# A change to a kernel

A Trainium2 kernel in Tile for eight cores. Each change is traced through the code before it is run; then its result is given, and at the end why.

## The inputs

From the reference program:

~~~python
D_MODEL = 2048
BATCH = 1
SEQ = 512
DEPTH = 1
SGU_WIDTH = D_MODEL // 2
SGU_CHUNK = 128
SGU_GROUPS = 8
SGU_GROUP_DIM = SGU_WIDTH // SGU_GROUPS
HY_WIDTH = D_MODEL // 2
HY_ORDER = 2
HY_SHORT = 3
HY_EMB = 33
HY_BANDS = (HY_EMB - 1) // 2
HY_FILTER_HIDDEN = 64
HY_DIRS = 2
HY_DECAY_TARGET = 1e-2
HY_FAST_DECAY = 0.3
HY_SLOW_DECAY = 1.5
HY_FILTER_INIT_SCALE = 0.05
N_BRANCHES = 2
D_FF = 4 * D_MODEL
IN_WIDTH = 2 * SGU_WIDTH + (HY_ORDER + 1) * HY_WIDTH + N_BRANCHES * D_MODEL
N_MOD = 6
DEEPNORM_ALPHA = (2.0 * DEPTH) ** 0.25
DEEPNORM_BETA = (8.0 * DEPTH) ** -0.25
LN_EPS = 1e-5
kernel_name = "hybrid_gmlp_hyena_deepnorm_adaln_block"
~~~

The reference program's inputs, by name, type and shape, before any split over the cores:

~~~text
x: bfloat16 [1, 512, 2048]
c: bfloat16 [1, 2048]
w_ada: bfloat16 [1, 2048, 12288]
b_ada: bfloat16 [1, 12288]
w_in: bfloat16 [1, 2048, 9216]
b_in: bfloat16 [1, 9216]
sgu_ln_g: bfloat16 [1, 1024]
sgu_ln_b: bfloat16 [1, 1024]
sgu_w: bfloat16 [1, 8, 128, 128]
sgu_b: bfloat16 [1, 8, 128]
hy_conv_w: bfloat16 [1, 3, 3072]
hy_conv_b: bfloat16 [1, 3072]
hy_w1: bfloat16 [1, 33, 64]
hy_b1: bfloat16 [1, 64]
hy_w2: bfloat16 [1, 64, 64]
hy_b2: bfloat16 [1, 64]
hy_freq: bfloat16 [1, 64]
hy_w3: bfloat16 [1, 64, 4096]
hy_skip: bfloat16 [1, 2, 1024]
w_branch_a: bfloat16 [1, 1024, 2048]
w_branch_b: bfloat16 [1, 1024, 2048]
w_o: bfloat16 [1, 2048, 2048]
b_o: bfloat16 [1, 2048]
ln1_g: bfloat16 [1, 2048]
ln1_b: bfloat16 [1, 2048]
w_m1: bfloat16 [1, 2048, 8192]
b_m1: bfloat16 [1, 8192]
w_m2: bfloat16 [1, 8192, 2048]
b_m2: bfloat16 [1, 2048]
ln2_g: bfloat16 [1, 2048]
ln2_b: bfloat16 [1, 2048]
~~~

## The kernel

This version passes the check below. Parts that the changes do not touch are left out, as marked.

~~~python
import math
from contextlib import contextmanager
import ml_dtypes
import numpy as np
import concourse.bass as bass
import concourse.tile as tile
from concourse import mybir
BF = mybir.dt.bfloat16
F32 = mybir.dt.float32
ACT = mybir.ActivationFunctionType
ALU = mybir.AluOpType
AX = mybir.AxisListType
GROUPS = [list(range(8))]
AXES = ("core_a", "core_b", "hbm")
L = 512
ALPHA = 2.0 ** 0.25
EPS = 1e-5
MAGIC = 1.5 * 2.0 ** 23
def input_shard_spec():
    return {
        "x": (None, AXES, None),
        "c": (None, AXES),
# ... lines 23 to 39 left out
def _split3(a):
    a = a.astype(np.float32)
    hi = a.astype(ml_dtypes.bfloat16)
    r = a - hi.astype(np.float32)
    mid = r.astype(ml_dtypes.bfloat16)
    lo = (r - mid.astype(np.float32)).astype(ml_dtypes.bfloat16)
    return hi, mid, lo
def _tiles(m):
    return np.ascontiguousarray(m.reshape(-1, 128, m.shape[1]).transpose(1, 0, 2))
# ... lines 49 to 75 left out
def kernel(tc, ins, outs):
    nc = tc.nc
    class Ordered:
        def __init__(self, eng, names):
            self.eng, self.names = eng, names
        def __getattr__(self, n):
            f = getattr(self.eng, n)
            if n not in self.names:
                return f
            return lambda *a, **k: tc.keep_in_program_order(f(*a, **k))
# ... lines 86 to 90 left out
    K = {n: nc.inline_tensor(a, name="const_" + n) for n, a in _constants().items()}
    I = {n: a for n, a in ins.items()}
    out = outs[0]
    dma = Ordered(nc.sync, ("dma_start",)).dma_start
    with tc.sbuf_pool(name="sb", bufs=1) as sb, tc.psum_pool(name="ps", bufs=1) as pp:
        def T(shape, dt=F32, name=None, tag=None):
            return sb.tile(list(shape), dt, name=name, tag=tag or name)
        def acc(name):
            return pp.tile([128, 512], F32, name=name, tag="acc", bufs=3)
        def ch(name):
            return pp.tile([128, 512], F32, name=name, tag="ch", bufs=3)
        turn = [0]
        def any_acc(name):
            turn[0] += 1
            return (acc, ch)[turn[0] % 2](name)
        def sm(name, shape=(128, 512), dt=F32):
            return pp.tile(list(shape), dt, name=name, tag="sm", bufs=2)
        def pinned(ins):
            seen = nc.cur_bb.bb.instructions
            at = next(i for i in range(len(seen) - 1, -1, -1) if seen[i] is ins)
            prev = next((i for i in reversed(seen[:at]) if i.engine == ins.engine), None)
            if prev is not None:
                tc.add_manual_dep(ins, prev.name, mybir.DependencyInfo(mybir.DependencyClass.NoSync, mybir.DependencyReason.DATA),
                                  reason="program order")
        @contextmanager
        def block(outs_, n, name):
            with tc.collective(replica_groups=GROUPS, shared_outs=outs_, sems=n, stream=name) as cc:
                for sig in cc.barrier_signals:
                    pinned(sig)
                yield cc
        def send(cc, i, dst, src, sync, pat, form="repeat"):
            inc = cc.remote_dma_broadcast_einops(dst, src, remote_sem=cc.sems[i], **{form: pat})
            pinned(cc.last_trigger.ins)
            cc.wait_inc(cc.sems[i], inc, acquire=[sync])
        def xchg(dst, src, pat, name):
            with block([dst], 1, name) as cc:
                send(cc, 0, dst, src, cc.shared_outs[0], pat)
# ... lines 128 to 131 left out
        wav = I["w_ada"][0].rearrange("(j p) c -> p j c", p=128)
        def load_wada1(i):
            dma(out=wada1[:, :, i * 1024:(i + 1) * 1024], in_=wav[:, :, i * 1024:(i + 1) * 1024])
# ... lines 135 to 138 left out
        dma(out=xt[:, 0:1024], in_=I["x"][0][:, 0:1024])
# ... lines 140 to 164 left out
        KS = [2 * r + j for j in range(2) for r in range(8)]
        def load_win(k):
            dma(out=win[:, k], in_=w5[k * 128:(k + 1) * 128, 2:5, bass.ds(pid * 128, 128)])
        def load_gate(g, a, z):
            dma(out=wgt[:, g, a:z, :], in_=w4[:, g, a:z, bass.ds(pid * 256, 256)])
        def load_uv(g, a, z):
            dma(out=wuv[:, g, a:z, :], in_=wz[:, g, a:z, bass.ds(pid * 128, 128)])
# ... lines 172 to 179 left out
        def xk(k):
            return xall[k // 4].rearrange("p r (k t) -> p k r t", t=64)[:, k % 4]
        def xf(k):
            return ct[:, k * 512:(k + 1) * 512]
        wo = ct[:, 8320:12416].rearrange("p (k c) -> p k c", c=256)
# ... lines 185 to 195 left out
        def warm(n):
            p = acc("warm")
            for _ in range(n):
                pe.matmul(p[:].rearrange("p (n c) -> p n c", n=4), ones[:], ones[:].unsqueeze(1).to_broadcast([128, 4, 128]), start=True, stop=True)
        def transpose_x(j):
            for k in range(8):
                pe.transpose(pxt[j][:, k * 64:(k + 1) * 64], xt[:, (8 * j + k) * 128:(8 * j + k + 1) * 128], eye[0:64, 0:64])
# ... lines 203 to 208 left out
        pc = pp.tile([128, 2], BF, name="pc", tag="ch", bufs=3)
        pe.transpose(pc[:, 0:2], crow[:], eye[0:2, 0:2])
        csil = T([128, 2], BF, "csil")
# ... lines 212 to 217 left out
        hl = T([64, 2, 512], BF, "hl", tag="q3")
        def sin_layer(p_in, b, nm, mid=None):
            y = T([64, 512], F32, "sy" + nm, tag=f"q{b}")
            v.tensor_scalar(y[:], p_in, fb[:, 2:3], fb[:, b:b + 1], ALU.mult, ALU.add)
            if mid:
                mid()
            n = T([64, 512], F32, "sn" + nm, tag="q2")
            v.tensor_scalar(n[:], y[:], MAGIC, MAGIC, ALU.add, ALU.subtract)
            v.tensor_tensor(y[:], y[:], n[:], ALU.subtract)
            return y
        def first_layer():
            pr0 = pp.tile([128, 4], BF, name="pr0", tag="ch", bufs=3)
            pe.transpose(pr0[0:64, 0:3], rowsf[:], eye[0:3, 0:3])
            col0 = T([64, 3], F32, "col0")
            v.tensor_copy(col0[:], pr0[0:64, 0:3])
            v.tensor_scalar(fb[:, 2:3], col0[:, 2:3], 1.0 / (2 * math.pi), None, ALU.mult)
            v.tensor_scalar(fb[:, 0:2], col0[:, 0:2], fb[:, 2:3], None, ALU.mult)
            p1 = acc("p1")
            for i in range(3):
                pe.matmul(p1[0:64, :], w1[:], feats[:, i, :], start=(i == 0), stop=(i == 2))
            return p1
        def first_sin(p1, mid):
            y1 = sin_layer(p1[0:64, :], 0, "1", mid)
            y1s.append(y1)
        y1s = []
        def second_layer():
            p2 = acc("p2")
            for i in range(2):
                pe.matmul(p2[0:64, :], w2r[:], hl[:, i, :], start=(i == 0), stop=(i == 1))
            return p2
        def modpart(lo, hi, wsl, nm, p=None, mid=None):
            n = hi - lo
            pm = p or any_acc("pm" + nm)
            for q in range(n):
                if mid and q == n // 2:
                    mid()
                for j in range(2):
                    pe.matmul(pm[:, q:q + 1], wsl(j, q), csil[:, j:j + 1], start=(j == 0), stop=(j == 1))
            part = T([128, n], F32, "mpart" + nm)
            s.copy(part[:], pm[:, 0:n])
            return part
        def modsum(al, lo, hi):
            v.tensor_reduce(mods[:, lo:hi], al.rearrange("p r f -> p f r"), AX.X, ALU.add)
            v.tensor_tensor(mods[:, lo:hi], mods[:, lo:hi], badc[:, lo:hi], ALU.add)
        pb = sm("pb", (128, 96), BF)
        badc = T([128, 96], F32, "badc")
        def bias():
            pe.transpose(pb[:], badar[:], eye[0:96, 0:96])
            v.tensor_copy(badc[:], pb[:])
            v.tensor_scalar(badc[:, 16:32], badc[:, 16:32], 1.0, None, ALU.add)
        def mpiece(h, nm, p=None, mid=None):
            return modpart(0, 16, lambda j, q: wada1[:, j, (q // 8 * 16 + 8 * h + q % 8) * 128:(q // 8 * 16 + 8 * h + q % 8 + 1) * 128], nm, p=p, mid=mid)
        mv = mods[:, 0:32].rearrange("p (s h k) -> p h s k", s=2, h=2)
        bav = badc[:, 0:32].rearrange("p (s h k) -> p h s k", s=2, h=2)
        def modsum1(h, al):
            v.tensor_reduce(mv[:, h], al[:].rearrange("p r (s k) -> p s k r", s=2), AX.X, ALU.add)
            v.tensor_tensor(mv[:, h], mv[:, h], bav[:, h], ALU.add)
        def modulate(k):
            v.tensor_scalar(xf(k).rearrange("p (r t) -> p r t", r=8), xk(k), mods[:, 16 + k:17 + k], mods[:, k:k + 1], ALU.mult, ALU.add)
# ... lines 277 to 281 left out
        for k in range(1, 16):
# ... lines 283 to 293 left out
            elif k == 9:
                dma(out=w3[:], in_=I["hy_w3"][0].rearrange("h (g c) -> h g c", c=1024)[:, :, bass.ds(pid * 128, 128)])
                dma(out=wind[:], in_=K["win"][bass.ds(pid, 1), :, :, :].rearrange("o p n c -> (o p) n c"))
                dma(out=skr[:], in_=I["hy_skip"][:, :, :])
            elif k == 10:
                load_gate(0, 12, 16)
            elif k == 11:
                dma(out=kdft, in_=K["kdft"][:, :, :, :, :])
        load_uv(1, 0, 8)
        load_uv(1, 8, 16)
        dma(out=fdft, in_=K["fdft"][:, :, :, :])
        load_uv(0, 0, 8)
        dma(out=idft, in_=K["idft"][:, :, :, :])
        load_uv(0, 8, 16)
        load_gate(1, 0, 8)
        load_gate(1, 8, 16)
        dma(out=wba, in_=I["w_branch_a"][0].rearrange("(k p) c -> p k c", p=128))
        dma(out=wbb, in_=I["w_branch_b"][0].rearrange("(k p) c -> p k c", p=128))
        wada2 = rt[:].rearrange("p (b j c) -> p b j c", b=4, j=2)
        wm1 = rt[:].rearrange("p (b k c) -> p b k c", b=4, k=16)
        l2r = T([128, 3, 256], BF, "l2r")
        def load_ada(a, z):
            for i in range(a, z):
                dma(out=wada2[:, i], in_=wav[:, :, 4096 + i * 2048:6144 + i * 2048])
        w3p = T([64, 2, 2, 128], BF, "w3p", tag="a3")
        def w3_sums():
            v.tensor_tensor(w3p[:, 0], w3[:, 0:2], w3[:, 2:4], ALU.add)
            v.tensor_tensor(w3p[:, 1], w3[:, 0:2], w3[:, 2:4], ALU.subtract)
        def filt(n):
            p = (acc if n == 2 else sm)(f"pg{n}")
            pe.matmul(p[:], h2f[:, n * 128:(n + 1) * 128], w3p[:].rearrange("h a b c -> h (a b c)"), start=True, stop=True)
            v.tensor_tensor(gt[:, n], p[:].rearrange("p (a c) -> p a c", c=128),
                            wind[:, n, :].unsqueeze(1).to_broadcast([128, 4, 128]), ALU.mult)
            if n == 0:
                v.scalar_tensor_tensor(gt[0:1, 0, 0:2, :], skr[:], 1.0 / 512.0, gt[0:1, 0, 0:2, :], ALU.mult, ALU.add)
        pacc = {g: ch(f"pin{g}") for g in (2, 3, 4)}
        pg0 = [acc(f"pgt0{j}") for j in range(2)]
        def inproj(k):
            for g in (2, 3, 4):
                pe.matmul(pacc[g][:], win[:, k, g - 2, :], xf(k), start=(k == 0), stop=(k == 15))
            for j in range(2):
                pe.matmul(pg0[j][:], wgt[:, 0, k, j * 128:(j + 1) * 128], xf(k), start=(k == 0), stop=(k == 15))
        def spectrum(kt):
            ps = [sm(f"psp{kt}{a}") for a in range(2)]
            for a in range(2):
                for ri in range(2):
                    for n in range(2):
                        pe.matmul(ps[a][:, ri * 256:(ri + 1) * 256], kdft[:, ri, a, n, kt * 128:(kt + 1) * 128],
                                  gt[:, 2 * a + n, 2 * ri:2 * ri + 2, :].rearrange("p a c -> p (a c)"), start=(n == 0), stop=(n == 1))
            se = T([128, 512], F32, f"se{kt}", tag="q3")
            s.copy(se[:], ps[0][:])
            for a, op in ((0, ALU.add), (1, ALU.subtract)):
                v.tensor_tensor(spec[:, kt + 2 * a].rearrange("p a b c -> p (a b c)"), se[:], ps[1][:], op)
        small = []
        sgw = T([128, 128], BF, "sgw")
        small.append(lambda: pool.dma_start(out=sgw[:], in_=I["sgu_w"][0, 0]))
        lbrb = T([1, 128], BF, "lbrb")
        small.append(lambda: pool.dma_start(out=lbrb[:], in_=I["sgu_ln_b"][:, :]))
        sbrb = T([1, 128], BF, "sbrb")
        small.append(lambda: pool.dma_start(out=sbrb[:], in_=I["sgu_b"][0]))
        small.append(lambda: pool.dma_start(out=rowsa[0:5, :], in_=bv[0:5120].rearrange("(g c) -> g c", c=1024)[:, bass.ds(pidg * 128, 128)]))
        for t in range(3):
            small.append(lambda t=t: pool.dma_start(out=rowsa[9 + 3 * t:12 + 3 * t, :],
                         in_=I["hy_conv_w"][0, t, :].rearrange("(g c) -> g c", c=1024)[:, bass.ds(pidg * 128, 128)]))
        small.append(lambda: pool.dma_start(out=rowsa[18:21, :], in_=I["hy_conv_b"][0, :].rearrange("(g c) -> g c", c=1024)[:, bass.ds(pidg * 128, 128)]))
        vbr = T([1, 128], BF, "vbr")
        small.append(lambda: pool.dma_start(out=vbr[:], in_=bv[1024:2048][bass.ds(pidg * 128, 128)].unsqueeze(0)))
        for g in range(2):
            small.append(lambda g=g: pool.dma_start(out=rowsa[5 + 2 * g:7 + 2 * g, :],
                         in_=bv[5120 + 2048 * g:7168 + 2048 * g][bass.ds(pidg * 256, 256)].rearrange("(a b) -> a b", b=128)))
        small.append(lambda: pool.dma_start(out=rowsb[0:1, :], in_=I["sgu_ln_g"][:, :]))
        small.append(lambda: pool.dma_start(out=rowsb[1:3, :], in_=I["b_o"][0, :].rearrange("(a b) -> a b", b=128)))
        for j, n in ((24, "ln1_g"), (26, "ln1_b")):
            small.append(lambda j=j, n=n: pool.dma_start(out=rowsb[j - 21:j - 19, :], in_=I[n][0, bass.ds(pidg * 256, 256)].rearrange("(a b) -> a b", b=128)))
        small.append(lambda: pool.dma_start(out=rowsb[7:15, :], in_=I["b_m1"][0, :].rearrange("(a b) -> a b", b=128)))
        lrow = T([32, 128], BF, "lrow")
        for j, n in ((0, "ln1_g"), (16, "ln1_b")):
            small.append(lambda j=j, n=n: pool.dma_start(out=lrow[j:j + 16, :], in_=I[n][0, :].rearrange("(a b) -> a b", b=128)))
        mal = [T([128, 8, 16], F32, f"mal1{h}") for h in range(2)]
        xown = T([128, 8, 2, 64], BF, "xown", tag="st1")
        with block([mal[0][:], mal[1][:]] + xall, 6, "in") as cc:
            send(cc, 1, xall[0], xto[:, 0, 0:256], xall[0], "R p f -> S p R f")
            send(cc, 0, mal[0][:], mpa[:], mal[0][:], "R p f -> S p R f")
            send(cc, 4, xall[1], xto[:, 0, 256:512], xall[1], "R p f -> S p R f")
            def first_tiles():
                modsum1(0, mal[0])
                modulate(0)
                modulate(1)
# ... lines 382 to 384 left out
            s.activation(h1[:], y1s[0][:], ACT.Sin, scale=6.283185)
            s.copy(hl[:, 0, :], h1[:])
            for k in range(2, 8):
                modulate(k)
# ... lines 389 to 391 left out
            transpose_x(1)
            s.copy(xto[:, 1, 0:256], pxt[1][:, 0:256])
            inproj(2)
            inproj(3)
            p2 = second_layer()
            mpb1 = mpiece(1, "b1", sm("pmb1"))
            y2 = sin_layer(p2[0:64, :], 1, "2")
            h2f = T([64, 512], BF, "h2f", tag="a4")
            s.activation(h2f[:], y2[:], ACT.Sin, scale=6.283185)
            send(cc, 2, mal[1][:], mpb1[:], mal[1][:], "R p f -> S p R f")
            send(cc, 3, xall[2], xto[:, 1, 0:256], xall[2], "R p f -> S p R f")
            s.copy(xto[:, 1, 256:512], pxt[1][:, 256:512])
            send(cc, 5, xall[3], xto[:, 1, 256:512], xall[3], "R p f -> S p R f")
            for k in range(4, 8):
                inproj(k)
            modsum1(1, mal[1])
            for k in range(8, 12):
                modulate(k)
            w3_sums()
            for k in range(12, 16):
                modulate(k)
        load_ada(0, 1)
        wsT = T([128, 128], BF, "wsT")
        rsr = T([1, 128], F32, "rsr", tag="vsq")
        lbr = T([1, 128], F32, "lbr")
        cola = T([128, 21], F32, "cola")
        rb = T([128, 128], F32, "rb")
        def sgu_rows(i):
            if i == 0:
                pwt = sm("pwt", (128, 128), BF)
                pe.transpose(pwt[:], sgw[:], eye[:])
                s.copy(wsT[:], pwt[:])
            elif i == 1:
                prs = sm("prs")
                pe.matmul(prs[0:1, 0:128], ones[:, 0:1], wsT[:], start=True, stop=True)
                s.copy(rsr[:], prs[0:1, 0:128])
                s.copy(lbr[:], lbrb[:])
            elif i == 2:
                prb = sm("prb")
                pe.matmul(prb[:, 0:128], lbr[:], rsr[:], start=True, stop=False)
                pe.matmul(prb[:, 0:128], ones[0:1, :], sbrb[:], start=False, stop=True)
                s.copy(rb[:], prb[:, 0:128])
            else:
                pra = sm("pra", (128, 21), BF)
                pe.transpose(pra[:], rowsa[:], eye[0:21, 0:21])
                s.copy(cola[:], pra[:])
        for i in range(8, 16):
            inproj(i)
# ... lines 440 to 461 left out
        def conv_a(g):
            s.activation(zps[g][:, 1:513], pacc[2 + g][:], ACT.Identity, bias=cola[:, 2 + g:3 + g])
            s.activation(c0s[g][:], zps[g][:, 0:512], ACT.Identity, bias=cola[:, 18 + g:19 + g], scale=cola[:, 9 + g:10 + g])
        def conv_v(g):
            zp, c0 = zps[g], c0s[g]
            v.scalar_tensor_tensor(c0[:], zp[:, 1:513], cola[:, 12 + g:13 + g], c0[:], ALU.mult, ALU.add)
            v.scalar_tensor_tensor(zc[:, g, :], zp[:, 2:514], cola[:, 15 + g:16 + g], c0[:], ALU.mult, ALU.add)
        ut = T([128, 4, 128], BF, "ut0", tag="b0")
        x1t = T([128, 4, 128], BF, "x1t", tag="b1")
        def fold(src):
            eo = T([128, 2, 256], BF, f"eo{src}", tag=("b2", "b3")[src])
            v.tensor_tensor(eo[:, 0, :], zc[:, src, 0:256], zc[:, src, 511:255:-1], ALU.add)
            v.tensor_tensor(eo[:, 1, :], zc[:, src, 0:256], zc[:, src, 511:255:-1], ALU.subtract)
            return eo
        def tok_major(src, dst, eo):
            p = sm(f"pzt{src}", (128, 512), BF)
            for n in range(4):
                pe.transpose(p[:, n * 128:(n + 1) * 128], eo[:, n // 2, n % 2 * 128:n % 2 * 128 + 128], eye[:])
            v.tensor_copy(dst[:].rearrange("p n c -> p (n c)"), p[:])
        gates = [[T([128, 512], BF, f"gate{g}{j}") for j in range(2)] for g in range(2)]
        pv = []
        def open_gate(g, j, p):
            s.activation(gates[g][j][:], p[:], ACT.Sigmoid, bias=cola[:, 5 + 2 * g + j:6 + 2 * g + j])
        def gate_steps():
            pv.append(acc("pv"))
            pe.matmul(pv[0][:].rearrange("p (n c) -> p n c", n=4), ones[0:1, :], vbr[:].unsqueeze(1).to_broadcast([1, 4, 128]),
                      start=True, stop=False, skip_group_check=True)
            for k in range(16):
                for n in range(4):
                    pe.matmul(pv[0][:, n * 128:(n + 1) * 128], xf(k)[:, n * 128:(n + 1) * 128], wuv[:, 1, k, :],
                              start=False, stop=(k == 15 and n == 3), skip_group_check=True)
                yield
            p = sm("pu")
            for k in range(16):
                pe.matmul(p[:], wuv[:, 0, k, :], xf(k), start=(k == 0), stop=(k == 15))
# ... lines 497 to 508 left out
        steps = gate_steps()
        def fill(n):
            for _ in range(n):
                next(steps, None)
# ... lines 513 to 517 left out
        uT = T([128, 512], BF, "uT", tag="a0")
        fill(13)
        tok_major(0, ut, eo)
        conv_v(1)
        eo = fold(1)
        fill(3)
        vg = T([128, 4, 128], F32, "vg", tag="q5")
        vst = T([128, 8], F32, "vst")
# ... lines 526 to 533 left out
        with block([vsa[:], xown[:], yall[0], yall[1], mixall[:], malb[:]], 9, "y") as cc:
            send(cc, 0, vsa[:], vst[:], vsa[:], "R p f -> S p R f")
            send(cc, 3, xown[:].rearrange("p r j t -> p r (j t)"),
                 xto[:].rearrange("p h (s q) -> p (h s) q", s=4), xown[:].rearrange("p r j t -> p r (j t)"),
                 "R p S f -> S p R f", "rearrange")
            yfs = [T([128, 4, 128], BF, f"yf{i}", tag=("b3", "a1")[i]) for i in range(2)]
            def forward(o, u):
                pf = [ch(f"pf{o}{i}") for i in range(2)]
                for i in range(2):
                    for kt in range(4):
                        for n in range(2):
                            pe.matmul(pf[i][:, kt * 128:(kt + 1) * 128], fdft[:, i, n, kt * 128:(kt + 1) * 128], u[:, 2 * i + n, :],
                                      start=(n == 0), stop=(n == 1))
                return pf
            def product(o, pf):
                uc = pf[0][:].rearrange("p (k c) -> p k c", c=128)
                us = pf[1][:].rearrange("p (k c) -> p k c", c=128)
                kr = spec[:, :, 0, o, :]
                ki = spec[:, :, 1, o, :]
                tmp = [T([128, 4, 128], BF, f"ct{i}", tag=f"q{i}") for i in range(4)]
                v.tensor_tensor(tmp[0][:], uc, kr, ALU.mult)
                v.tensor_tensor(tmp[3][:], uc, ki, ALU.mult)
                v.tensor_tensor(tmp[1][:], us, ki, ALU.mult)
                v.tensor_tensor(yfs[0][:], tmp[0][:], tmp[1][:], ALU.subtract)
                v.tensor_tensor(tmp[2][:], us, kr, ALU.mult)
                v.tensor_tensor(yfs[1][:], tmp[2][:], tmp[3][:], ALU.add)
            t2 = [T([128, 512], F32, f"cvt{i}", tag=f"z{i}") for i in range(2)]
            for i in range(2):
                pool.tensor_scalar(t2[i][:], zps[2][:, 1 + i:513 + i], cola[:, 14 + 3 * i:15 + 3 * i], None, ALU.mult)
                pool.tensor_tensor(zc[:, 2, :] if i else c0s[2][:], c0s[2][:], t2[i][:], ALU.add)
            pf = forward(0, ut)
            fill(3)
            tok_major(1, x1t, eo)
            product(0, pf)
            v.tensor_copy(wada2[0:1, 1:4, 0, 0:1], yfs[1][0:1, 0, 0:3].unsqueeze(2))
            load_ada(1, 4)
            fill(13)
            pi = ch("pi0")
            for i in range(2):
                for n in range(2):
                    for kt in range(4):
                        c = (2 * i + n) * 128
                        pe.matmul(pi[:, c:c + 128], idft[:, i, kt, n * 128:(n + 1) * 128], yfs[i][:, kt, :], start=(kt == 0), stop=(kt == 3))
            ut1 = T([128, 4, 128], BF, "ut1", tag="b2")
            um = [T([128, 2, 256], BF, f"um{i}", tag=f"q{i}") for i in range(2)]
            pih = pi[:].rearrange("p (i c) -> p i c", i=2)
            xh = x1t[:].rearrange("p (i n) c -> p i (n c)", i=2)
            for i in range(2):
                v.tensor_tensor(um[i][:], pih, xh if i == 0 else xh[:, ::-1, :], ALU.mult)
            for i in range(2):
                v.tensor_tensor(ut1[:, 2 * i:2 * i + 2, :].rearrange("p n c -> p (n c)"), um[i][:, 0, :], um[i][:, 1, :], ALU.add)
            prw = sm("prw", (128, 16), BF)
            pe.transpose(prw[:, 0:15], rowsb[:], eye[0:15, 0:15])
            colb = T([128, 15], F32, "colb")
            v.tensor_copy(colb[:], prw[:, 0:15])
            fill(7)
            vs = T([128, 8], F32, "vs")
            v.tensor_reduce(vs[:], vsa[:].rearrange("p r f -> p f r"), AX.X, ALU.add)
# ... lines 592 to 603 left out
            product(1, pf)
            fill(9)
            pmx = sm("pmx")
            for n in range(4):
                pe.matmul(pmx[:, n * 128:(n + 1) * 128], vn[:, n, :], wsT[:], start=True, stop=True)
            mx = T([128, 4, 128], F32, "mx", tag="q4")
            v.scalar_tensor_tensor(mx[:], pmx[:].rearrange("p (n q) -> p n q", q=128), colb[:, 0:1],
                                   rb[:].unsqueeze(1).to_broadcast([128, 4, 128]), ALU.mult, ALU.add)
            ya = T([128, 512], BF, "ya", tag="a3")
            v.tensor_tensor(ya[:], mx[:].rearrange("p n q -> p (n q)"), uT[:], ALU.mult)
            send(cc, 1, yall[0], ya[:], yall[0], "R p f -> S p R f")
            fill(5)
            pi = ch("pi1")
            for i in range(2):
                for kt in range(4):
                    pe.matmul(pi[:, i * 256:(i + 1) * 256], yfs[i][:, kt, :], idft[:, i, kt, :], start=(kt == 0), stop=(kt == 3))
            yb = T([128, 512], BF, "yb", tag="b4")
            di = T([128, 256], F32, "di", tag="q2")
            s.copy(di[:], pi[:, 256:512])
            sd = T([128, 2, 256], F32, "sd", tag="q3")
            v.tensor_tensor(sd[:, 0, :], pi[:, 0:256], di[:], ALU.add)
            v.tensor_tensor(sd[:, 1, :], pi[:, 0:256], di[:], ALU.subtract)
            v.tensor_tensor(yb[:, 0:256], sd[:, 0, :], zc[:, 2, 0:256], ALU.mult)
            v.tensor_tensor(yb[:, 511:255:-1], sd[:, 1, :], zc[:, 2, 511:255:-1], ALU.mult)
            send(cc, 2, yall[1], yb[:], yall[1], "R p f -> S p R f")
            v.tensor_copy(wo[0:1, 0, 0:1], yb[0:1, 0:1])
            dma(out=wo, in_=I["w_o"][0].rearrange("(k p) c -> p k c", p=128))
            fill(64)
            mpb = modpart(32, 80, lambda j, q: wada2[:, q // 16, j, q % 16 * 128:(q % 16 + 1) * 128], "b")
            qall = ct[:, 0:8256].rearrange("p (h r j f) -> p h r j f", h=2, r=8, j=2)
            stall = T([8, 2, 2, 512], BF, "stall", tag="SZ")
            malg = T([128, 8, 16], F32, "malg")
            ta = T([128, 2, 512], F32, "ta", tag="RJ")
            m1v = I["w_m1"][0].rearrange("(k p) c -> p k c", p=128)
            m2v = I["w_m2"][0].rearrange("(r f p) c -> p f r c", r=8, f=8)
            wm2 = et[:].rearrange("p (f r c) -> p f r c", f=8, r=8)
            def load_wm1(c):
                for q in range(2):
                    dma(out=wm1[:, c, 8 * q:8 * q + 8, :], in_=m1v[:, 8 * q:8 * q + 8, c * 256:(c + 1) * 256])
            s.copy(wm1[0:1, 0, 0:16:8, 0:1], mpb[0:1, 0:2].unsqueeze(2))
            load_wm1(0)
            def bra(h):
                hs = slice(h * 256, (h + 1) * 256)
                for j in range(2):
                    p = acc(f"pa{h}{j}")
                    for k in range(8):
                        pe.matmul(p[:, 0:256], wba[:, k, j * 128:(j + 1) * 128], yall[0][:, k, hs], start=(k == 0), stop=(k == 7))
                    v.tensor_tensor(ta[:, j, hs], p[:, 0:256], gates[0][j][:, hs], ALU.mult)
            lng = T([128, 32], F32, "lng")
            own = T([128, 4, 2], F32, "own")
            gall = T([128, 16], F32, "gall")
            ball = T([128, 16], F32, "ball")
            gown = T([128, 2], F32, "gown")
            gbo = T([128, 2], F32, "gbo")
            send(cc, 8, malb[:], mpb[:], malb[:], "R p f -> S p R f")
            plr = sm("plr", (128, 32), BF)
            pe.transpose(plr[:], lrow[:], eye[0:32, 0:32])
            v.tensor_copy(lng[:], plr[:])
            bra(0)
            for h in range(2):
                hs = slice(h * 256, (h + 1) * 256)
                for j in range(2):
                    mix = T([128, 256], BF, f"mix{h}{j}", tag=f"b{2 * h + j}")
                    p = ch(f"pbh{h}{j}")
                    for k in range(8):
                        pe.matmul(p[:, 0:256], wbb[:, k, j * 128:(j + 1) * 128], yall[1][:, k, hs], start=(k == 0), stop=(k == 7))
                    tb = T([128, 256], F32, f"tb{j}", tag=("a2", "a4")[j])
                    v.tensor_tensor(tb[:], p[:, 0:256], gates[1][j][:, hs], ALU.mult)
                    v.tensor_tensor(mix[:], tb[:], ta[:, j, hs], ALU.add)
                    send(cc, 4 + 2 * h + j, mixall[:, h, :, j, :], mix[:], mixall[:, h, :, j, :], "R p f -> S p R f")
                if h:
                    v.tensor_copy(wm1[0:1, 1, 0:16:8, 0:1], mix[0:1, 0:2].unsqueeze(2))
                    load_wm1(1)
                if h == 0:
                    bra(1)
        with block([qall[:], stall[:], malg[:]], 7, "mid") as cc:
            modsum(malb[:], 32, 80)
            for i in range(3):
                v.tensor_copy(own[:, i, :], mods[:, bass.ds(pidv * 2 + (32 + 16 * i), 2)])
            v.tensor_tensor(gbo[:], own[:, 0, :], colb[:, 1:3], ALU.mult)
            xb = [T([128, 512], F32, f"xb{j}", tag=f"q{2 + j}") for j in range(2)]
            for j in range(2):
                v.tensor_scalar(xb[j][:].rearrange("p (r t) -> p r t", t=64), xown[:, :, j, :], ALPHA, gbo[:, j:j + 1], ALU.mult, ALU.add)
            v.scalar_tensor_tensor(gown[:], own[:, 2, :], 1.0, colb[:, 3:5], ALU.add, ALU.mult)
            v.scalar_tensor_tensor(gall[:], mods[:, 64:80], 1.0, lng[:, 0:16], ALU.add, ALU.mult)
            v.scalar_tensor_tensor(ball[:], mods[:, 64:80], 1.0, lng[:, 16:32], ALU.add, ALU.mult)
            v.tensor_tensor(ball[:], ball[:], mods[:, 48:64], ALU.add)
            qf = qall[:, 0].rearrange("p r j f -> p (r j) f")
            v.tensor_copy(qf[:, :, 256], gall[:])
            v.tensor_copy(qf[:, :, 257], ball[:])
            r1 = T([128, 2, 512], F32, "r1", tag="RJ")
            rbf = T([128, 2, 512], BF, "rbf", tag="q4")
            rsq = T([128, 2, 512], BF, "rsq", tag="q5")
            def project(h, j):
                hs = slice(h * 256, (h + 1) * 256)
                q = T([128, 256], BF, f"qs{h}{j}", tag=("b4", "a3", "b2", "b3")[2 * h + j])
                p = any_acc(f"po{h}{j}")
                for i, k in enumerate(KS):
                    pe.matmul(p[:, 0:256], wo[:, k, j * 128:(j + 1) * 128], mixall[:, h, k // 2, k % 2, :], start=(i == 0), stop=(i == 15))
                v.scalar_tensor_tensor(r1[:, j, hs], p[:, 0:256], own[:, 0, j:j + 1], xb[j][:, hs], ALU.mult, ALU.add)
                s.activation(q[:], r1[:, j, hs], ACT.Copy, scale=gown[:, j:j + 1])
                v.tensor_copy(rbf[:, j, hs], r1[:, j, hs])
                s.activation(rsq[:, j, hs], r1[:, j, hs], ACT.Square)
                send(cc, 2 * h + j, qall[:, h, :, j, 0:256], q[:], qall[:, h, :, j, :], "R p f -> S p R f")
                if h == 1:
                    c = 2 + j
                    if j == 0:
                        v.tensor_copy(wm1[0:1, c, 0:16:8, 0:1], q[0:1, 0:2].unsqueeze(2))
                    if j == 0:
                        load_wm1(c)
            def sums(h):
                hs = slice(h * 256, (h + 1) * 256)
                pst = sm(f"pst{h}")
                for i, t in ((0, rbf), (1, rsq)):
                    for j in range(2):
                        pe.matmul(pst[0:1, i * 256:(i + 1) * 256], ones[:, 0:1], t[:, j, hs], start=(j == 0), stop=(j == 1))
                st = T([1, 2, 512], BF, f"st{h}", tag=("z1", "st1")[h])
                v.tensor_copy(st[:, 0, :], pst[0:1, :])
                v.tensor_tensor(st[:, 1, :], pst[0:1, :], st[:, 0, :], ALU.subtract)
                send(cc, 4 + h, stall[:, h], st[:], stall[:, h], "R p a f -> S (R p) a f")
            project(0, 0)
            project(0, 1)
            project(1, 0)
            sums(0)
            project(1, 1)
            mpg = modpart(80, 96, lambda j, q: wada2[:, 3, j, q * 128:(q + 1) * 128], "g")
            load_wm1(3)
            for j, n in enumerate(("ln2_g", "ln2_b", "b_m2")):
                dma(out=l2r[:, j, :], in_=I[n][:, :].to_broadcast([128, 256]))
            abr = T([128, 256], BF, "abr", tag="z1")
            dma(out=abr[:], in_=I["ln1_b"][:, bass.ds(pid * 256, 256)].to_broadcast([128, 256]))
            send(cc, 6, malg[:], mpg[:], malg[:], "R p f -> S p R f")
            def up(h, f):
                n = 258 if h == 0 else 256
                p = any_acc(f"pm1{h}{f}")
                for i, k in enumerate(KS):
                    pe.matmul(p[:, 0:n], wm1[:, f // 2, k, f % 2 * 128:f % 2 * 128 + 128], qall[:, h, k // 2, k % 2, 0:n],
                              start=(i == 0), stop=(i == 15))
                return p
            pm = {(0, 0): up(0, 0)}
            sums(1)
        mub = T([128, 512], F32, "mub", tag="z0")
        std = T([128, 512], F32, "std", tag="z2")
        var = T([128, 512], F32, "var", tag="q0")
        gb = T([128, 8, 2], F32, "gb")
        rst2 = T([128, 4], F32, "rst2")
        rst = T([128, 4], F32, "rst")
        fall0 = T([128, 8, 8, 256], BF, "fall0", tag="RB")
        fall1 = T([128, 4, 8, 256], BF, "fall1", tag="RD")
        fall2 = ct[:, 8320:16512].rearrange("p (f r c) -> p f r c", f=4, r=8)
        fall = [[fall0[:, f] for f in range(8)], [fall1[:, f] for f in range(4)] + [fall2[:, f] for f in range(4)]]
        ftb = T([128, 4, 256], BF, "ftb", tag="q1")
        def stats(h):
            hs = slice(h * 256, (h + 1) * 256)
            ps = sm(f"pstb{h}")
            for i in range(2):
                pe.matmul(ps[:], ones[0:8, :], stall[:, h, i, :], start=(i == 0), stop=(i == 1))
            v.tensor_scalar(mub[:, hs], ps[:, 0:256], 1.0 / 2048.0, None, ALU.mult)
            v.tensor_tensor(var[:, hs], mub[:, hs], mub[:, hs], ALU.mult)
            v.scalar_tensor_tensor(var[:, hs], ps[:, 256:512], 1.0 / 2048.0, var[:, hs], ALU.mult, ALU.subtract)
            v.tensor_scalar(var[:, hs], var[:, hs], EPS, None, ALU.add)
            s.activation(std[:, hs], var[:, hs], ACT.Sqrt)
        def tok_scale(h):
            hs = slice(h * 256, (h + 1) * 256)
            pr2 = sm(f"pr2{h}")
            for n in range(2):
                for q in range(2):
                    c = q * 256 + n * 128
                    for i in range(2):
                        pe.matmul(pr2[:, 2 * q + n:2 * q + n + 1], stall[:, h, i, c:c + 128], ones[0:8, 0:1], start=(i == 0), stop=(i == 1))
            ms = T([128, 2, 2], F32, f"ms{h}")
            m2 = T([128, 2], F32, f"mm{h}")
            v.tensor_scalar(ms[:].rearrange("p q n -> p (q n)"), pr2[:, 0:4], 1.0 / 2048.0, None, ALU.mult)
            v.tensor_tensor(m2[:], ms[:, 0, :], ms[:, 0, :], ALU.mult)
            v.scalar_tensor_tensor(m2[:], ms[:, 1, :], EPS, m2[:], ALU.add, ALU.subtract)
            s.activation(m2[:], m2[:], ACT.Sqrt)
            v.reciprocal(rst[:, 2 * h:2 * h + 2], m2[:])
            v.tensor_tensor(rst2[:, 2 * h:2 * h + 2], rst[:, 2 * h:2 * h + 2], rst[:, 2 * h:2 * h + 2], ALU.mult)
        dg = T([128, 2, 128], F32, "dg", tag="q3")
        dgh = T([128, 2, 2, 128], BF, "dgh", tag="a0")
        g2b = T([128, 256], F32, "g2b", tag="gate00")
        gbm2 = T([128, 256], F32, "gbm2", tag="gate01")
        x1 = T([128, 2, 512], BF, "x1", tag="q2")
        lg = T([128, 2], F32, "lg")
        def g2_diag():
            v.tensor_scalar(lg[:], colb[:, 3:5], ALPHA, None, ALU.mult)
            for j in range(2):
                v.tensor_scalar(dg[:, j, :], eye[:], own[:, 3, j:j + 1], None, ALU.mult)
            v.tensor_copy(dgh[:, 0], dg[:])
            v.tensor_tensor(dgh[:, 1], dg[:], dgh[:, 0], ALU.subtract)
        def g2_rows():
            pg2 = sm("pg2")
            for i in range(2):
                pe.matmul(pg2[:, 0:256], ones[:], dgh[:, i].rearrange("p j c -> p (j c)"), start=(i == 0), stop=(i == 1))
            v.tensor_copy(g2b[:], pg2[:, 0:256])
            v.tensor_tensor(gbm2[:], g2b[:], l2r[:, 2, :], ALU.mult)
            v.scalar_tensor_tensor(gbm2[:], abr[:], ALPHA, gbm2[:], ALU.mult, ALU.add)
        def residual(h, j):
            hs = slice(h * 256, (h + 1) * 256)
            v.tensor_tensor(r1[:, j, hs], r1[:, j, hs], mub[:, hs], ALU.subtract)
            v.tensor_scalar(x1[:, j, hs], r1[:, j, hs], lg[:, j:j + 1], None, ALU.mult)
        sall = [T([128, 8, 4 if n == 3 else 2], F32, f"sall{n}") for n in range(4)]
        with block([fall0[:], fall1[:], fall2, sall[0][:]], 17, "ffn") as cc:
            for h in range(2):
                hs = slice(h * 256, (h + 1) * 256)
                for f in range(8):
                    p = pm[h, f] if (h, f) in pm else up(h, f)
                    if f == 0:
                        pm[h, 1] = up(h, 1)
                        pm[h, 2] = up(h, 2)
                        stats(h)
                    if h == 0:
                        v.tensor_scalar(gb[:, f, 0:1], p[:, 256:257], -1.0, None, ALU.mult)
                        v.tensor_tensor(gb[:, f, 1:2], p[:, 257:258], colb[:, 7 + f:8 + f], ALU.add)
                    a = T([128, 256], F32, f"fa{f % 2}", tag=("a2", "a4")[f % 2])
                    v.scalar_tensor_tensor(a[:], mub[:, hs], gb[:, f, 0:1], p[:, 0:256], ALU.mult, ALU.add)
                    v.scalar_tensor_tensor(a[:], std[:, hs], gb[:, f, 1:2], a[:], ALU.mult, ALU.add)
                    ft = T([128, 256], BF, f"ft{f}", tag=("b4", "a3", "b0", "b1")[f])[:] if f < 4 else ftb[:, f - 4, :]
                    if h == 0:
                        v.tensor_copy(wm2[0:1, f, 0, 0:1], a[0:1, 0:1])
                        dma(out=wm2[:, f], in_=m2v[:, f])
                    s.activation(a[:], a[:], ACT.Relu)
                    s.activation(ft, a[:], ACT.Square)
                    send(cc, 8 * h + f, fall[h][f], ft, fall[h][f], "R p f -> S p R f")
                    if f == 3 and h == 0:
                        modsum(malg[:], 80, 96)
                        v.tensor_copy(own[:, 3, :], mods[:, bass.ds(pidv * 2 + 80, 2)])
                    if f == 4 and h == 0:
                        g2_diag()
                    if f == 7:
                        tok_scale(h)
                    if f == 2 and h == 1:
                        g2_rows()
                    if f in (5, 6):
                        residual(h, f - 5)
            base = T([128, 4, 256], F32, "base", tag="RJ")
            oall = ct[:, 0:8192].rearrange("p (n r c) -> p n r c", n=4, r=8)
            def down(n):
                p = any_acc(f"pm2{n}")
                fo = [a[:, :, (n % 2) * 128:(n % 2) * 128 + 128] for a in fall[n // 2]]
                r2 = T([128, 256], F32, f"r2_{n % 2}", tag=("gate10", "a0")[n % 2])
                parts = 2 if n == 3 else 1
                w = 256 // parts
                s2 = T([128, 2, parts], F32, f"s2_{n}")
                r2s = T([128, 256], F32, f"r2s{n % 2}", tag=("gate11", "a1")[n % 2])
                for q in range(parts):
                    cs = slice(q * w, (q + 1) * w)
                    if q:
                        p = any_acc(f"pm2{n}h")
                    for f in range(8):
                        for r in range(8):
                            pe.matmul(p[:, cs], fo[f][:, r, :], wm2[:, f, r, cs], start=(f == 0 and r == 0), stop=(f == 7 and r == 7))
                        if n == 0 and f < 4:
                            px = sm(f"px1{f}", (128, 256), BF)
                            for j in range(2):
                                pe.transpose(px[:, j * 128:(j + 1) * 128], x1[:, j, f * 128:(f + 1) * 128], eye[:])
# ... lines 860 to 865 left out
            def norm(n, r2):
# ... lines 867 to 870 left out
                parts = 2 if n == 3 else 1
                v.tensor_reduce(m2[:], sall[n][:].rearrange("p r (a b) -> p a r b", a=2), AX.XY, ALU.add)
                v.scalar_tensor_tensor(rs[:, 0:1], m2[:, 0:1], 1.0 / 2048.0 ** 2, m2[:, 0:1], ALU.mult, ALU.mult)
                v.tensor_scalar(mu[:], m2[:, 0:1], 1.0 / 2048.0, None, ALU.mult)
# ... lines 875 to 881 left out
            r2, s2 = down(0)
            send(cc, 16, sall[0][:], s2, sall[0][:], "R p f -> S p R f")
            yo = norm(0, r2)
        with block([oall] + [sall[n][:] for n in range(1, 4)], 11, "out") as cc:
            for n in range(4):
                if n:
                    r2, s2 = down(n)
                    send(cc, n, sall[n][:], s2, sall[n][:], "R p f -> S p R f")
                    yo = norm(n, r2)
                for h in range(1 if n < 3 else 4):
                    ps = slice(0, 128) if n < 3 else slice(32 * h, 32 * h + 32)
                    send(cc, 4 + n + h, oall[ps, n], yo[ps, :], oall[ps, n], "R p f -> S p R f")
                for h in range(1 if n < 3 else 4):
                    ps = slice(0, 128) if n < 3 else slice(32 * h, 32 * h + 32)
                    dma(out=out[0][n * 128 + ps.start:n * 128 + ps.stop, :], in_=oall[ps, n].rearrange("p r c -> p (r c)"))
~~~

## The check

Each version is built for the chip and then run in the instruction-level simulator with its race detector on. The run must end, and the outputs must be finite and agree with the reference within bounds. A version can fail by a data race, a semaphore race, a deadlock, NaN or inf, wrong values, a read of memory that it has not written, or a refusal by the build. The simulator fills memory that was never written with NaN and refuses most reads of bytes that still belong to an earlier tile. Tile gives a tile its slot at its first write; tiles of one tag take their slots in the order in which the code first writes them, while other ready work may be reordered; a deadlock over slots is found when the kernel is built. The race detector takes semaphore waits and drains, with what follows from them, as order. Queue order serves between TensorE's matmuls and transposes, except in the row-tile case below; on another engine it does not order a compute instruction's write after an earlier compute instruction's read, whatever the distance. It also counts as data races, when nothing orders them, two engines on one PSUM bank and 32-partition quadrant, reads included; two matmuls from different row tiles of one tiling mode into one bank and quadrant; and two Pool instructions in which different Q7 cores both read or both write the same 16 partitions, the cores being counted from each operand's start partition. A wait on an engine's compute instruction covers its earlier compute instructions. Most reads of SBUF or PSUM bytes last written under another tensor's name are refused, padding included.

## Change 1, to the kernel above

~~~diff
--- before.py
+++ after.py
@@ -410,7 +410,7 @@
             w3_sums()
             for k in range(12, 16):
                 modulate(k)
-        load_ada(0, 1)
+        load_ada(0, 2)
         wsT = T([128, 128], BF, "wsT")
         rsr = T([1, 128], F32, "rsr", tag="vsq")
         lbr = T([1, 128], F32, "lbr")
@@ -565,8 +565,10 @@
             fill(3)
             tok_major(1, x1t, eo)
             product(0, pf)
-            v.tensor_copy(wada2[0:1, 1:4, 0, 0:1], yfs[1][0:1, 0, 0:3].unsqueeze(2))
-            load_ada(1, 4)
+            v.tensor_copy(wada2[0:1, 2, 0, 0:1], yfs[1][0:1, 0, 0:1])
+            load_ada(2, 3)
+            v.tensor_copy(wo[0:1, 0, 0:1], yfs[1][0:1, 0, 0:1])
+            dma(out=wo, in_=I["w_o"][0].rearrange("(k p) c -> p k c", p=128))
             fill(13)
             pi = ch("pi0")
             for i in range(2):
@@ -626,10 +628,15 @@
             v.tensor_tensor(yb[:, 0:256], sd[:, 0, :], zc[:, 2, 0:256], ALU.mult)
             v.tensor_tensor(yb[:, 511:255:-1], sd[:, 1, :], zc[:, 2, 511:255:-1], ALU.mult)
             send(cc, 2, yall[1], yb[:], yall[1], "R p f -> S p R f")
-            v.tensor_copy(wo[0:1, 0, 0:1], yb[0:1, 0:1])
-            dma(out=wo, in_=I["w_o"][0].rearrange("(k p) c -> p k c", p=128))
+            p = any_acc("pmb")
+            for q in range(48):
+                if q % 5 == 0:
+                    fill(1)
+                for j in range(2):
+                    pe.matmul(p[:, q:q + 1], wada2[:, q // 16, j, q % 16 * 128:(q % 16 + 1) * 128], csil[:, j:j + 1], start=(j == 0), stop=(j == 1))
             fill(64)
-            mpb = modpart(32, 80, lambda j, q: wada2[:, q // 16, j, q % 16 * 128:(q % 16 + 1) * 128], "b")
+            mpb = T([128, 48], F32, "mpb")
+            s.copy(mpb[:], p[:, 0:48])
             qall = ct[:, 0:8256].rearrange("p (h r j f) -> p h r j f", h=2, r=8, j=2)
             stall = T([8, 2, 2, 512], BF, "stall", tag="SZ")
             malg = T([128, 8, 16], F32, "malg")
@@ -637,8 +644,8 @@
             m1v = I["w_m1"][0].rearrange("(k p) c -> p k c", p=128)
             m2v = I["w_m2"][0].rearrange("(r f p) c -> p f r c", r=8, f=8)
             wm2 = et[:].rearrange("p (f r c) -> p f r c", f=8, r=8)
-            def load_wm1(c):
-                for q in range(2):
+            def load_wm1(c, *qs):
+                for q in qs or range(2):
                     dma(out=wm1[:, c, 8 * q:8 * q + 8, :], in_=m1v[:, 8 * q:8 * q + 8, c * 256:(c + 1) * 256])
             s.copy(wm1[0:1, 0, 0:16:8, 0:1], mpb[0:1, 0:2].unsqueeze(2))
             load_wm1(0)
@@ -672,11 +679,11 @@
                     v.tensor_tensor(mix[:], tb[:], ta[:, j, hs], ALU.add)
                     send(cc, 4 + 2 * h + j, mixall[:, h, :, j, :], mix[:], mixall[:, h, :, j, :], "R p f -> S p R f")
                 if h:
-                    v.tensor_copy(wm1[0:1, 1, 0:16:8, 0:1], mix[0:1, 0:2].unsqueeze(2))
-                    load_wm1(1)
+                    v.tensor_copy(wm1[0:1, 1, 0:1, 0:1], mix[0:1, 0:1].unsqueeze(2))
+                    load_wm1(1, 0)
                 if h == 0:
                     bra(1)
-        with block([qall[:], stall[:], malg[:]], 7, "mid") as cc:
+        with block([qall[:], stall[:]], 6, "mid") as cc:
             modsum(malb[:], 32, 80)
             for i in range(3):
                 v.tensor_copy(own[:, i, :], mods[:, bass.ds(pidv * 2 + (32 + 16 * i), 2)])
@@ -705,12 +712,12 @@
                 v.tensor_copy(rbf[:, j, hs], r1[:, j, hs])
                 s.activation(rsq[:, j, hs], r1[:, j, hs], ACT.Square)
                 send(cc, 2 * h + j, qall[:, h, :, j, 0:256], q[:], qall[:, h, :, j, :], "R p f -> S p R f")
+                if h == 0 and j == 1:
+                    v.tensor_copy(wm1[0:1, 1, 8:9, 0:1], q[0:1, 0:1].unsqueeze(2))
+                    load_wm1(1, 1)
                 if h == 1:
-                    c = 2 + j
-                    if j == 0:
-                        v.tensor_copy(wm1[0:1, c, 0:16:8, 0:1], q[0:1, 0:2].unsqueeze(2))
-                    if j == 0:
-                        load_wm1(c)
+                    v.tensor_copy(wm1[0:1, 2 + j, 0:16:8, 0:1], q[0:1, 0:2].unsqueeze(2))
+                    load_wm1(2 + j)
             def sums(h):
                 hs = slice(h * 256, (h + 1) * 256)
                 pst = sm(f"pst{h}")
@@ -726,13 +733,10 @@
             project(1, 0)
             sums(0)
             project(1, 1)
-            mpg = modpart(80, 96, lambda j, q: wada2[:, 3, j, q * 128:(q + 1) * 128], "g")
-            load_wm1(3)
             for j, n in enumerate(("ln2_g", "ln2_b", "b_m2")):
                 dma(out=l2r[:, j, :], in_=I[n][:, :].to_broadcast([128, 256]))
             abr = T([128, 256], BF, "abr", tag="z1")
             dma(out=abr[:], in_=I["ln1_b"][:, bass.ds(pid * 256, 256)].to_broadcast([128, 256]))
-            send(cc, 6, malg[:], mpg[:], malg[:], "R p f -> S p R f")
             def up(h, f):
                 n = 258 if h == 0 else 256
                 p = any_acc(f"pm1{h}{f}")
@@ -748,7 +752,19 @@
         gb = T([128, 8, 2], F32, "gb")
         rst2 = T([128, 4], F32, "rst2")
         rst = T([128, 4], F32, "rst")
-        fall0 = T([128, 8, 8, 256], BF, "fall0", tag="RB")
+        fallb = T([128, 18432], BF, "fallb", tag="RB")
+        fall0 = fallb[:, 0:16384].rearrange("p (f r c) -> p f r c", f=8, r=8)
+        wada3 = fallb[:, 16384:18432].rearrange("p (j c) -> p j c", j=2)
+        mpg = T([128, 16], F32, "mpg")
+        def load_g2(h, after):
+            v.tensor_copy(wada3[0:1, 0, 0:1], after)
+            dma(out=wada3, in_=wav[:, :, 10240 + h * 1024:11264 + h * 1024])
+        def g2_part(h):
+            p = sm(f"pmg{h}")
+            for q in range(8):
+                for j in range(2):
+                    pe.matmul(p[:, q:q + 1], wada3[:, j, q * 128:(q + 1) * 128], csil[:, j:j + 1], start=(j == 0), stop=(j == 1))
+            s.copy(mpg[:, 8 * h:8 * h + 8], p[:, 0:8])
         fall1 = T([128, 4, 8, 256], BF, "fall1", tag="RD")
         fall2 = ct[:, 8320:16512].rearrange("p (f r c) -> p f r c", f=4, r=8)
         fall = [[fall0[:, f] for f in range(8)], [fall1[:, f] for f in range(4)] + [fall2[:, f] for f in range(4)]]
@@ -785,8 +801,8 @@
         gbm2 = T([128, 256], F32, "gbm2", tag="gate01")
         x1 = T([128, 2, 512], BF, "x1", tag="q2")
         lg = T([128, 2], F32, "lg")
+        v.tensor_scalar(lg[:], colb[:, 3:5], ALPHA, None, ALU.mult)
         def g2_diag():
-            v.tensor_scalar(lg[:], colb[:, 3:5], ALPHA, None, ALU.mult)
             for j in range(2):
                 v.tensor_scalar(dg[:, j, :], eye[:], own[:, 3, j:j + 1], None, ALU.mult)
             v.tensor_copy(dgh[:, 0], dg[:])
@@ -803,7 +819,7 @@
             v.tensor_tensor(r1[:, j, hs], r1[:, j, hs], mub[:, hs], ALU.subtract)
             v.tensor_scalar(x1[:, j, hs], r1[:, j, hs], lg[:, j:j + 1], None, ALU.mult)
         sall = [T([128, 8, 4 if n == 3 else 2], F32, f"sall{n}") for n in range(4)]
-        with block([fall0[:], fall1[:], fall2, sall[0][:]], 17, "ffn") as cc:
+        with block([fall0, fall1[:], fall2, sall[0][:], malg[:]], 18, "ffn") as cc:
             for h in range(2):
                 hs = slice(h * 256, (h + 1) * 256)
                 for f in range(8):
@@ -825,14 +841,22 @@
                     s.activation(a[:], a[:], ACT.Relu)
                     s.activation(ft, a[:], ACT.Square)
                     send(cc, 8 * h + f, fall[h][f], ft, fall[h][f], "R p f -> S p R f")
-                    if f == 3 and h == 0:
+                    if f == 1 and h == 0:
+                        load_g2(0, a[0:1, 0:1])
+                    if f == 4 and h == 0:
+                        g2_part(0)
+                        load_g2(1, a[0:1, 0:1])
+                    if f == 7 and h == 0:
+                        g2_part(1)
+                        send(cc, 17, malg[:], mpg[:], malg[:], "R p f -> S p R f")
+                    if f == 3 and h == 1:
                         modsum(malg[:], 80, 96)
                         v.tensor_copy(own[:, 3, :], mods[:, bass.ds(pidv * 2 + 80, 2)])
-                    if f == 4 and h == 0:
+                    if f == 4 and h == 1:
                         g2_diag()
                     if f == 7:
                         tok_scale(h)
-                    if f == 2 and h == 1:
+                    if f == 6 and h == 1:
                         g2_rows()
                     if f in (5, 6):
                         residual(h, f - 5)
~~~

### Trace

1. Hunks in order.
 - `load_ada(0, 2)`: chunk 1 of `rt` is loaded earlier.
 - After `product(0)`: `wada2` chunk 2 only. The load of `wo` (`ct` 8320:12416) moves up, with a one-element guard before each.
 - `modpart(..., "b")` becomes an inline loop on `any_acc("pmb")` with `fill(1)` inside and a new tile `mpb`.
 - `load_wm1(c, *qs)`: chunk 1 is split into halves, and chunks 2 and 3 both load in `project(1, j)`.
 - Block "mid" goes from 7 to 6 semaphores and loses `malg` and `mpg`.
 - `fallb` [128, 18432] BF on tag RB is new, with views `fall0` and `wada3`; `load_g2` and `g2_part` are new.
 - `lg` is written earlier. Block "ffn" goes from 17 to 18 semaphores and gains `malg`.
 - `modsum` and `g2_diag` move to h = 1, and `g2_rows` moves there from f = 2 to f = 6.

2. `rt` views. A `wada2` chunk is 2*2048 = 4096 elements and a `wm1` chunk is 16*256 = 4096, so chunk c of one is chunk c of the other. `wada2` chunks 0, 1, 2 are loaded by `load_ada(0, 2)` and `load_ada(2, 3)`. The loop reads `q // 16` for q = 0..47, so chunks 0..2. Chunk 3 has no `wada2` reader left: the old one was the removed `modpart(80, 96, ...)`. Every loaded chunk has its reader, and every reader its load.

3. Does an earlier load destroy something still wanted? The passing text writes chunks 1 to 3 right after `product(0)`, so nothing read after that lives there. Chunk 1 now goes ahead of `inproj(8..15)` and the hidden lines 440 to 461. A tenant of chunk 1 read in that window (`kdft`, for instance) would be lost, but the placement lines are left out. No printed line puts one there.

4. `wo` early. Between the new and old places the code reads `fdft` in the second forward transform, `idft` in `pi0` and `pi1`, `wgt`/`wuv` in the fills, and `xf(k)`. `xf(15)` ends at 16*512 = 8192, below 8320, so it is clear. Are `fdft` or `idft` inside 8320:12416? Their views are in the left-out lines. The old guard read `yb`, which follows `pi1`; that would suit either pacing or an overlap. The neighbouring guards, such as `mix` for `wm1` chunk 1, hold back bytes long free, so pacing is a sufficient reading. This remains the largest unseen dependence.

5. Guard shapes. `wo[0:1, 0, 0:1]` and `wada2[0:1, 2, 0, 0:1]` are [1, 1], as is `yfs[1][0:1, 0, 0:1]`. The VectorE guard and then the DMA write the same tile, so Tile orders them.

6. The `pmb` loop. For q = 0, `fill(1)`, then j = 0 start, j = 1 stop into column 0; q = 5 fills again; q = 47 is the last column; fills come at 0, 5, ..., 45, ten in all. Each `start=True` clears the bits of the whole bank, as the Trainium skill's PSUM page states, but earlier columns are already complete and only data matters to them. The fills fall between columns, never between j = 0 and j = 1, and their groups are in other tiles, which means other banks.

7. Can `pmb` held open over `fill(64)` jam a tag? Each of acc and ch has three buffers. `pi1` is read by `di` and `sd` before `pmb`. The generator's tail is partly left out; to block on `pmb` it would have to keep three tiles of one tag live alongside it. The one remaining gate output, j = 1, makes one. Its `open_gate` read stands before `s.copy(mpb[:], p[:, 0:48])` in the text, so no cycle shows.

8. `p` is read as `p[:, 0:48]` after `fill(64)`; a generator has its own locals, so the name still means `pmb`. ScalarE reads PSUM and writes SBUF fp32, which is legal. `mpb` has 48 columns for `malb`.

9. `load_wm1(1, 0)`: `qs` is `(0,)`, a non-empty tuple, so k 0..7 load; `load_wm1(1, 1)` loads k 8..15 in `project(0, 1)`. The guards sit at k = 0 and k = 8, [1, 1, 1] on both sides. Chunks 2 and 3 load whole at h = 1 for j = 0, 1. `up(h, f)` reads chunk `f // 2`, 0..3, all loaded.

10. Semaphores. "mid" uses 0..3 from `2 * h + j` and 4, 5 from `4 + h`: six. "ffn" uses 0..15, 16 for `sall[0]`, 17 for `malg`: eighteen. The counts match.

11. Space for `fallb`: 36,864 bytes against 32,768. The total cannot be formed, since tag RB's other tiles are left out. `win` 16*3*128 = 6144, `wgt` 2*16*256 = 8192 and `wuv` 2*16*128 = 4096 add to 18432, exactly the new width. That fits a slot already this large, though no printed line names it.

12. `wada3`. Columns 10240 + h*1024 for h = 0, 1 cover 10240:12288, the range of the old chunk i = 3. `g2_part(h)` reads q = 0..7 by 128, ending at 1024, and fills `mpg[:, 8h:8h+8]`, so all sixteen columns are written before send 17. Bytes 16384:18432 are outside `fall0`, so remote writes never touch them.

13. Does the reload race the first half's reads? At h = 0, f = 4, `g2_part(0)` precedes `load_g2(1, ...)`; the guard and DMA overwrite bytes that PE read, in one tile, and Tile puts the wait there. The guard reads `a` after the in-place Relu; it needs only an ordered value, and the DMA replaces it.

14. Is there a loop of waits in "ffn"? PE at f = 4 waits for the DMA begun at f = 1; that needs `a` of f = 1, from PE work already past. At f = 7 it waits for the DMA guarded by `a` of f = 4. The sm tag holds two: `pstb0`, `pmg0`, `pmg1` and `pr20` follow in text order, each read by VectorE or ScalarE before the second one after it. All edges point backward.

15. `malg`: sent at h = 0, f = 7 and summed at h = 1, f = 3, then `own[:, 3]`, `g2_diag` at f = 4 and `g2_rows` at f = 6. No core needs the sum before sending, so the exchange completes. `g2b` and `gbm2` exist before `down(0)`.

16. `residual(0, 0)` at h = 0, f = 5 reads `lg`, which `g2_diag` used to write first. The line `v.tensor_scalar(lg[:], colb[:, 3:5], ALPHA, None, ALU.mult)` now stands before the block and closes that. `abr` on z1 lives until f = 6 with no later z1 tile printed. `dgh` on a0 precedes `r2_1` on a0.

17. `any_acc` parity shifts by one because `pmg` uses sm. At f = 0 three `up` tiles are live, at most two per tag, within three buffers.

18. Weighing: no printed line yields a fault. The riskiest new access is the early `wo` load, whose overlap with `fdft`/`idft` rests on left-out views; if they overlapped, values would be wrong. Among printed accesses the riskiest is the `wada3` reload, closed by `g2_part(0)` standing before `load_g2(1, a[0:1, 0:1])` on one tracked tile. The forecast is a pass.

Verdict before the run: it passes the check (chance of passing: 75 in 100).

### Result

The version passed the check.

## Why change 1 passed

A near version read memory that it had not written, or went out of bounds:

~~~text
concourse.bass_interp.WorkerFailure: Worker process crashed during simulation: 1 (exit code 1), 2 (exit code 1), 3 (exit code 1), 4 (exit code 1), 5 (exit code 1), 6 (exit code 1), 7 (exit code 1), 8 (exit code 1)
Worker 1 raised RuntimeError: Attempt to read data for sbuf tensor lg_1274 (id: 149) accessed memory that's uninitialized
(The other workers' errors are in this exception's `raised`, and on stderr.)
~~~

From that version to this one:

~~~diff
--- before.py
+++ after.py
@@ -802,6 +802,6 @@
         x1 = T([128, 2, 512], BF, "x1", tag="q2")
         lg = T([128, 2], F32, "lg")
+        v.tensor_scalar(lg[:], colb[:, 3:5], ALPHA, None, ALU.mult)
         def g2_diag():
-            v.tensor_scalar(lg[:], colb[:, 3:5], ALPHA, None, ALU.mult)
             for j in range(2):
                 v.tensor_scalar(dg[:, j, :], eye[:], own[:, 3, j:j + 1], None, ALU.mult)
~~~

The easiest place to break was the move of the last of the four `wada2` parts, the one that gives `mpg`, into block "ffn". `g2_diag()` now runs at `f == 4 and h == 1`, but `residual(h, f - 5)` still runs at f = 5 and 6 for both h, so its first call is at h = 0, f = 5. That call reads `lg[:, j:j + 1]` as the per-partition scalar of `v.tensor_scalar(x1[:, j, hs], ...)`.

In the passing kernel `g2_diag()` ran at `f == 4 and h == 0`, one trip before that read, so its own `lg` line protected it. In the near version the line stayed inside `g2_diag`, so the reads at h = 0, f = 5 and 6 come before any write. The message names that tile: "sbuf tensor lg_1274" is "uninitialized".

Here `v.tensor_scalar(lg[:], colb[:, 3:5], ALPHA, None, ALU.mult)` stands before the block. Its source `colb` was filled in block "y" by `v.tensor_copy(colb[:], prw[:, 0:15])`, so the write depends on nothing from the moved exchange. Tile tracks read-after-write on the tile and gives the later read its order.

The rule comes from the check: a version can fail by a read of memory that it has not written. Order in the code decides which access is first.

On a chip. No chip run of this version is shown, and a pass in the simulator leaves that open.

The trace in hindsight. The forecast was right. Step 16 decided it: it found the first reader, `residual(0, 0)` at h = 0, f = 5, and the line that closes it, though step 18 ranked the `wo` and `wada3` accesses as riskier. Step 12 is wrong in the word "Bytes" before 16384:18432: the numbers count bf16 elements of `fallb`, and its point, that `wada3` lies outside `fall0`, stands. Steps 3, 4, 7 and 11 rested on left-out lines; the pass settles for the simulator that the early loads of `rt` chunk 1 and `wo` destroy nothing still read, that `pmb` jams no tag, and that `fallb` fits.

To carry over. When a block of work is moved later, list every tile it writes and find each one's first reader: a small by-product such as `lg` may be needed at the old time by code that did not move.
